# A change to a kernel

A Trainium2 kernel in Tile. Each change is traced through the code before it is run; then its result is given, and at the end why.

## The inputs

From the reference program:

~~~python
D_MODEL = 1024
BATCH = 1
SEQ = 2048
DEPTH = 2
N_MEM = 256
N_MIXERS = 2
N_A = (DEPTH + 1) // 2
N_B = DEPTH // 2
MIX_WIDTH = D_MODEL
MEM_HEADS = 4
MEM_HEAD_DIM = MIX_WIDTH // 4 // MEM_HEADS
MEM_WIDTH = MEM_HEADS * MEM_HEAD_DIM
MIXER_WIDTH = MIX_WIDTH - MEM_WIDTH
GLA_HEADS = 4
GLA_DV = MIXER_WIDTH // GLA_HEADS
GLA_DK = GLA_DV // 2
GLA_HK = GLA_HEADS * GLA_DK
GLA_GATE_RANK = 16
GLA_GATE_TAU = 16.0
GLA_CHUNK = 64
GLA_IN = 2 * GLA_HK + MIXER_WIDTH + GLA_GATE_RANK + MEM_WIDTH + MIX_WIDTH
DIL_GROUPS = ((128, 1), (512, 4), (2048, 16))
DIL_HEADS = 6
DIL_HEAD_DIM = MIXER_WIDTH // DIL_HEADS
DIL_IN = len(DIL_GROUPS) * 3 * MIXER_WIDTH + MEM_WIDTH + MIX_WIDTH
ROPE_THETA = 500000.0
ROPE_DIM = DIL_HEAD_DIM // 4
NORM_EPS = 1e-6
kernel_name = "hybrid_gla_dilated_memxattn"
_drawn_inputs = setup_inputs
def setup_inputs(seed: int = 0) -> dict:
    key = jax.random.key(seed)
    ks = jax.random.split(key, 16)
    f32 = jnp.float32
    nrm = lambda k, shape, scale: jax.random.normal(k, shape, f32) * scale
    return {
        "x": nrm(ks[0], (BATCH, SEQ, D_MODEL), 1.0),
        "mem": nrm(ks[1], (BATCH, N_MEM, D_MODEL), 1.0),
        "mem_norm_w": 1.0 + nrm(ks[2], (D_MODEL,), 0.02),
        "norm_w": 1.0 + nrm(ks[3], (DEPTH, D_MODEL), 0.02),
        "w_memkv": nrm(ks[4], (DEPTH, D_MODEL, 2 * MEM_WIDTH), D_MODEL ** -0.5),
        "w_out": nrm(ks[5], (DEPTH, MIX_WIDTH, D_MODEL), MIX_WIDTH ** -0.5),
        "w_in_a": nrm(ks[6], (N_A, D_MODEL, GLA_IN), D_MODEL ** -0.5),
        "w_gate_up": nrm(ks[7], (N_A, GLA_GATE_RANK, GLA_HK), GLA_GATE_RANK ** -0.5),
        "b_gate": nrm(ks[8], (N_A, GLA_HK), 0.1),
        "gla_norm_w": 1.0 + nrm(ks[9], (N_A, GLA_DV), 0.02),
        "w_in_b": nrm(ks[10], (N_B, D_MODEL, DIL_IN), D_MODEL ** -0.5),
        "final_norm_w": 1.0 + nrm(ks[11], (D_MODEL,), 0.02),
    }
def setup_inputs(seed=0):
    import zlib
    import numpy as np
    out = dict(_drawn_inputs(seed))
    spreads = {}
    factors = {'mem_norm_w': 8.0,
     'norm_w': 3.057,
     'b_gate': 2.872,
     'gla_norm_w': 5.984,
     'final_norm_w': 2.829}
    for name, (base, spread) in spreads.items():
        noise = np.random.default_rng([zlib.crc32(name.encode()), seed]).standard_normal(out[name].shape)
        drawn = base * np.exp(spread * noise) if base else spread * noise
        out[name] = __import__('jax').numpy.asarray(drawn.astype(out[name].dtype))
    for name, factor in factors.items():
        out[name] = (out[name] * factor).astype(out[name].dtype)
    return out
~~~

## The kernel

This version passes the check below. Parts that the changes do not touch are left out, as marked.

~~~python
import math
from contextlib import ExitStack
import concourse.bass as bass
import concourse.tile as tile
from concourse import mybir
F32 = mybir.dt.float32
F32R = mybir.dt.float32r
F16 = mybir.dt.float16
BF16 = mybir.dt.bfloat16
I32 = mybir.dt.int32
AF = mybir.ActivationFunctionType
ALU = mybir.AluOpType
AX = mybir.AxisListType
P = 128
T = 2048
D = 1024
KT = 8
NB = 16
EPS = 1e-6
HA = 4
DK = 96
DV = 192
NMEM = 256
SQ = 2.0 ** -16
SP = 2.0 ** 14
NEG = -3.0e38
GROUPS = ((1, 16), (4, 4), (16, 1))
SWAP = [(i + 16) % 32 for i in range(32)]
def trunk(ctx, tc, a, out):
    nc = tc.nc
    PE, V, A, G, SY = nc.tensor, nc.vector, nc.scalar, nc.gpsimd, nc.sync
    uid = [0]
    def tl(pool, shape, dt, tag):
        uid[0] += 1
        return pool.tile(shape, dt, name=f"{tag}_{uid[0]}", tag=tag)
    def pool(name, bufs=1, side="left", space=None):
        kw = {"space": space} if space is not None else {"side": side}
        return tc.tile_pool(name=name, bufs=bufs, **kw)
    PS = bass.MemoryType.PSUM
    ps_mm = ctx.enter_context(pool("ps_mm", 2, space=PS))
    ps_tr = ctx.enter_context(pool("ps_tr", 2, space=PS))
    ps_g = ctx.enter_context(pool("ps_g", 2, space=PS))
    ps_o = ctx.enter_context(pool("ps_o", 1, space=PS))
    ps_x = ctx.enter_context(pool("ps_x", 1, space=PS))
    dram = ctx.enter_context(pool("dram", 1, space=bass.MemoryType.DRAM))
    cp = ctx.enter_context(pool("const", 1))
    sp = ctx.enter_context(pool("small", 4))
    stg = ctx.enter_context(pool("stg", 1))
    def bank(p_):
        return tl(p_, [P, 512], F32, p_.name)
    def cload(name, shape, dt=F32, src=None):
        t = tl(cp, shape, dt, name)
        SY.dma_start(t, a[name] if src is None else src)
        return t
    A.preload_act_table_set("natural_log_exp_and_others")
# ... lines 56 to 62 left out
    def col(n=1):
        ncol[0] += n
        return cols[:, ncol[0] - n:ncol[0]]
# ... lines 66 to 73 left out
    def bcast_row(ap, n):
        return bass.AP(tensor=ap.tensor, offset=ap.offset, ap=[[0, P], [1, n]])
    def pow2(dst_s, dst_inv, src, lo, target):
        e = tl(sp, [P, 1], F32, "p2e")
        V.tensor_scalar(out=e, in0=src, scalar1=lo, scalar2=None, op0=ALU.max)
        V.tensor_scalar(out=e.bitcast(I32), in0=e.bitcast(I32), scalar1=0x7F800000,
                        scalar2=None, op0=ALU.bitwise_and)
        V.tensor_scalar(out=dst_inv, in0=e, scalar1=1.0 / target, scalar2=None, op0=ALU.mult)
        V.reciprocal(dst_s, dst_inv)
    def colsum(src):
        t = bank(ps_tr)
        PE.matmul(t[:, 0:1], ones, src, start=True, stop=True)
        return t[:, 0:1]
    def load_w(wt, srcs, n, invh, staging, tag, cps, dve_sq=False):
        raw = tl(staging, [P, KT, n], F32, tag)
        for c0, ap in srcs:
# ... lines 90 to 94 left out
        for i in range(2):
            hv = raw[:, 4 * i:4 * i + 4, :]
            jv = wt[:, 1, 4 * i:4 * i + 4, :].bitcast(BF16)
            if dve_sq and i == 1:
                V.tensor_tensor_reduce(out=jv, in0=hv, in1=hv, scale=1.0, scalar=0.0, op0=ALU.mult,
                                       op1=ALU.add, accum_out=rm[:, i:i + 1])
            else:
                A.activation(out=jv, in_=hv, func=AF.Square, accum_out=rm[:, i:i + 1])
        tot = bank(cps)[:, 0:1]
        for i in range(2):
            PE.matmul(tot, ones, rm[:, i:i + 1], start=i == 0, stop=i == 1)
        s = tl(sp, [P, 1], F32, "ws")
        A.activation(out=s, in_=tot, func=AF.Ln, bias=tiny)
        A.activation(out=s, in_=s, func=AF.Exp, scale=-0.5, bias=lscale)
        V.tensor_scalar(out=s.bitcast(I32), in0=s.bitcast(I32), scalar1=0x7F800000, scalar2=None,
                        op0=ALU.bitwise_and)
        inv = col()
        V.reciprocal(inv, s)
        for i in range(2):
            ks = slice(4 * i, 4 * i + 4)
            A.activation(out=wt[:, 0, ks], in_=raw[:, ks], func=AF.Copy, scale=s)
            V.scalar_tensor_tensor(out=wt[:, 1, ks], in0=raw[:, ks], scalar=s, in1=wt[:, 0, ks],
                                   op0=ALU.mult, op1=ALU.subtract)
        if invh is not None:
            V.tensor_tensor(out=inv, in0=inv, in1=invh, op=ALU.mult)
        return inv
    def load_w256(ap, invh, wpool, spool=None, cps=None):
        wt = tl(wpool, [P, 2, KT, 256], F16, "w")
        return wt, load_w(wt, [(0, ap)], 256, invh, spool or stg, "stg", cps or ps_tr)
    def rstd_of(ss, n, dim):
        t = tl(sp, [P, n], F32, f"rs{n}")
        A.activation(out=t, in_=ss, func=AF.Ln, scale=1.0 / dim, bias=eps)
        A.activation(out=t, in_=t, func=AF.Exp, scale=-0.5)
        return t
    def rowss(x, junkp):
        j = tl(junkp, [P, D], BF16, "e")
        ss = tl(sp, [P, 1], F32, "ss")
        A.activation(out=j, in_=x, func=AF.Square, accum_out=ss)
        return ss
    def split_T(src, n, emit):
        for k0 in range(0, n, 4):
            k1 = min(k0 + 4, n)
            t = bank(ps_tr)
            for k in range(k0, k1):
                PE.transpose(t[:, (k - k0) * P:(k - k0 + 1) * P], src[:, k * P:(k + 1) * P], ident)
            emit(k0, k1, t[:, :(k1 - k0) * P])
    def mm3(o, sh, sl, mh, ml, first, last):
        PE.matmul(o, sh, mh, start=first, stop=False)
        PE.matmul(o, sh, ml, start=False, stop=False)
        PE.matmul(o, sl, mh, start=False, stop=last)
    def proj(o, hT, wt, c0, n):
        for k in range(KT):
            mm3(o, hT[:, 0, k, :], hT[:, 1, k, :], wt[:, 0, k, c0:c0 + n], wt[:, 1, k, c0:c0 + n],
                k == 0, k == KT - 1)
    def mem_kv(i, memT, spools):
# ... lines 150 to 155 left out
        for j, w in ((0, wk), (1, wv)):
            t = bank(ps_mm)
            for m in range(2):
                for k in range(KT):
                    ms = slice(m * P, (m + 1) * P)
                    PE.matmul(t[:, m * 256:(m + 1) * 256], w[:, k, ms] if j == 0 else memT[:, k, ms],
                              memT[:, k, :] if j == 0 else w[:, k, :], start=k == 0, stop=k == KT - 1)
            rm = tl(sp, [P, 1], F32, "rm")
            V.tensor_reduce(out=rm, in_=t, axis=AX.X, op=ALU.max, apply_absolute_value=True)
            tot = colsum(rm)
            s = tl(sp, [P, 1], F32, "ws")
# ... lines 167 to 184 left out
        V.tensor_scalar(out=sc, in0=iq, scalar1=invs[0], scalar2=0.125 / SQ, op0=ALU.mult, op1=ALU.mult)
        ov = col()
        V.tensor_scalar(out=ov, in0=invs[1], scalar1=1.0 / SP, scalar2=None, op0=ALU.mult)
        return kk, kl, vm, sc, neg_of(sc), ov
    def split_qm(t, wk):
        q2 = tl(wk, [P, 4, 2, 64], F16, "qm")
        tv = t.rearrange("p (h d) -> p h d", h=4)
        A.activation(out=q2[:, :, 0, :], in_=tv, func=AF.Copy, scale=SQ)
        V.scalar_tensor_tensor(out=q2[:, :, 1, :], in0=tv, scalar=SQ, in1=q2[:, :, 0, :], op0=ALU.mult,
                               op1=ALU.subtract)
        return q2
    def mem_scores(mem, q2, wk, tg):
# ... lines 197 to 199 left out
        for j in range(4):
            PE.transpose(t[:, j * P:(j + 1) * P], q2[:, j].rearrange("p a d -> p (a d)"), id16)
        V.tensor_copy(qmT, t[:, :512])
        den = tl(sp, [P, 4], F32, "mden")
        mx = tl(sp, [P, 4], F32, "mmx")
        ps = []
        for hh in range(2):
            s = bank(ps_g)
            for jj in range(2):
                j = hh * 2 + jj
                o = s[:, jj * 256:(jj + 1) * 256]
                PE.matmul(o, qmT[:, j * P:(j + 1) * P], kk[:, j, :], start=True, stop=False)
                PE.matmul(o, qmT[0:64, j * P:(j + 1) * P], kl[:, j, :], start=False, stop=True)
            m2 = mx[:, hh * 2:hh * 2 + 2]
            V.tensor_reduce(out=m2, in_=s.rearrange("p (a b) -> p a b", a=2), axis=AX.X, op=ALU.max)
# ... lines 215 to 222 left out
    def mem_pv(mem, sd, om, po):
        kk, kl, vm, sc, nsc, ov = mem
        ps, den = sd
        o = bank(po)
        ov2 = o.rearrange("p (a n) -> p a n", a=2)
        for hh in range(2):
            pt = ps[hh].bitcast(F16).rearrange("p (a n) -> p a n", a=2)
            def emit2(k0, k1, t, pt=pt):
                A.activation(out=pt[:, 0, :], in_=t, func=AF.Copy, scale=SP)
                V.scalar_tensor_tensor(out=pt[:, 1, :], in0=t, scalar=SP, in1=pt[:, 0, :], op0=ALU.mult,
                                       op1=ALU.subtract)
            split_T(ps[hh], 4, emit2)
            for jj in range(2):
                j = hh * 2 + jj
                for m in range(2):
                    ts = slice((jj * 2 + m) * P, (jj * 2 + m + 1) * P)
                    vs = slice(m * 256 + j * 64, m * 256 + (j + 1) * 64)
                    PE.matmul(ov2[:, :, j * 64:(j + 1) * 64], pt[:, 0, ts], vm[:, :, vs], start=m == 0,
                              stop=False)
                    PE.matmul(ov2[:, 0, j * 64:(j + 1) * 64], pt[:, 1, ts], vm[:, 0, vs], start=False,
                              stop=m == 1)
        V.reciprocal(den, den)
        V.tensor_scalar(out=den, in0=den, scalar1=ov, scalar2=None, op0=ALU.mult)
        A.activation(out=om, in_=o[:, 256:512], func=AF.Copy)
        V.tensor_tensor(out=om, in0=o[:, 0:256], in1=om, op=ALU.add)
        omv = om.rearrange("p (h d) -> p h d", h=4)
        V.tensor_tensor(out=omv, in0=omv, in1=den.unsqueeze(2).to_broadcast([P, 4, 64]), op=ALU.mult)
    def silu(ps, n, inv, neg, dst, wk):
        e = tl(wk, [P, 512], F32, "e")
        for c0 in range(0, n, 512 if len(inv) == 1 else 256):
            j = c0 // 256
            w = min(n, 512) if len(inv) == 1 else 256
            V.tensor_scalar(out=e[:, c0:c0 + w], in0=ps[:, c0:c0 + w], scalar1=neg[j], scalar2=87.0,
                            op0=ALU.mult, op1=ALU.min)
        A.activation(out=e[:, :n], in_=e[:, :n], func=AF.Exp)
        A.activation(out=e[:, :n], in_=e[:, :n], func=AF.Ln, bias=one1)
        A.activation(out=e[:, :n], in_=e[:, :n], func=AF.Exp, scale=-1.0)
        for c0 in range(0, n, 512 if len(inv) == 1 else 256):
            j = c0 // 256
            w = min(n, 512) if len(inv) == 1 else 256
            V.scalar_tensor_tensor(out=dst[:, c0:c0 + w], in0=ps[:, c0:c0 + w], scalar=inv[j],
                                   in1=e[:, c0:c0 + w], op0=ALU.mult, op1=ALU.mult)
    def neg_of(inv):
        t = col()
        V.tensor_scalar(out=t, in0=inv, scalar1=-1.0, scalar2=None, op0=ALU.mult)
        return t
    x, w_in_a, w_in_b = a["x"], a["w_in_a"], a["w_in_b"]
    hT_d = [tl(dram, [P, 2, KT, P], F16, f"hTd{b}") for b in range(NB)]
    og_d = [tl(dram, [P, 768], F32, f"ogd{b}") for b in range(NB)]
    x1_d = tl(dram, [T, D], F32, "x1d")
    o_d = [[tl(dram, [P, T], F32, f"od{h}_{g}") for g in range(3)] for h in range(6)]
# ... lines 274 to 280 left out
    sga = pa_ctx.enter_context(pool("sga", 1))
    cn = pa_ctx.enter_context(pool("cn", 1))
    def norm_w_scaled(i, p_, apply=True):
        nwb = tl(p_, [P, D], F32, f"nwb{i}")
        SY.dma_start(nwb, bcast_row(a["norm_w"][i], D))
        m = tl(sp, [P, 1], F32, "rm")
        V.tensor_reduce(out=m, in_=nwb, axis=AX.X, op=ALU.max, apply_absolute_value=True)
        s = tl(sp, [P, 1], F32, "ws")
        inv = col()
        pow2(s, inv, m, 2.0 ** -20, 2.0 ** 9)
        if not apply:
            s0 = col()
            V.tensor_copy(s0, s)
            return nwb, inv, s0
        V.tensor_scalar(out=nwb, in0=nwb, scalar1=s, scalar2=None, op0=ALU.mult)
        return nwb, inv
    with ExitStack() as c1:
        k1 = c1.enter_context(pool("k1", 2, "right"))
        k2 = c1.enter_context(pool("k2", 1, "right"))
        k0 = c1.enter_context(pool("k0", 1, "right"))
        w1 = c1.enter_context(pool("w1", 1, "right"))
        s1 = c1.enter_context(pool("s1", 1, "right"))
        def load_x(b):
            xt = tl(k1, [P, D], F32, "x")
            SY.dma_start(xt, x[b * P:(b + 1) * P, :])
            return xt
        def lw1(c0, n, spool, tag="stg"):
            wt = tl(w1, [P, 2, KT, n], F16, f"w1_{c0}")
            return wt, load_w(wt, [(0, w_in_a[:, c0:c0 + n])], n, invh0, spool, tag, ps_x, c0 != 1280)
        xts = {0: load_x(0)}
        nw0, invh0, sh0 = norm_w_scaled(0, k0, False)
        def ga(b):
            xt = xts.pop(b)
            if b > 0 and b + 1 < NB:
                xts[b + 1] = load_x(b + 1)
            r = rstd_of(rowss(xt, k2), 1, D)
            V.scalar_tensor_tensor(out=xt, in0=xt, scalar=r, in1=nw0, op0=ALU.mult, op1=ALU.mult)
            hT = tl(k1, [P, 2, KT, P], F16, "hT")
            def emit(k0, k1_, t):
                hi = hT[:, 0, k0:k1_, :].rearrange("p k n -> p (k n)")
                A.activation(out=hi, in_=t, func=AF.Copy, scale=sh0)
                V.scalar_tensor_tensor(out=hT[:, 1, k0:k1_, :].rearrange("p k n -> p (k n)"), in0=t,
                                       scalar=sh0, in1=hi, op0=ALU.mult, op1=ALU.subtract)
            split_T(xt, KT, emit)
            SY.dma_start(hT_d[b], hT)
            return hT
        wv2, iv2 = lw1(1280, 272, s1)
        hs = [ga(0)]
        xts[1] = load_x(1)
        hs.append(ga(1))
        wv0, iv0 = lw1(768, 256, stg)
        wv1, iv1 = lw1(1024, 256, sga)
# ... lines 333 to 336 left out
        for j, i_ in ((0, iq0), (1, iqk)):
            V.tensor_scalar(out=iqs[:, j:j + 1], in0=i_, scalar1=DK ** -0.5, scalar2=None, op0=ALU.mult)
        wraw = tl(k0, [96, 384], F32, "wraw")
        G.memset(wraw, 0.0)
        for r0 in (0, 32, 64):
            SY.dma_start(wraw[r0:r0 + 16, :], a["w_gate_up"])
            if r0 != 32:
                SY.dma_start(wraw[r0 + 16:r0 + 17, :], a["b_gate"])
        gnw = tl(k2, [P, DV], F32, "gnw")
        SY.dma_start(gnw, bcast_row(a["gla_norm_w"][0], DV))
        bmix = col()
        V.tensor_reduce(out=bmix, in_=gnw, axis=AX.X, op=ALU.max, apply_absolute_value=True)
        wgu = tl(k0, [96, 384], F32R, "wgu")
        A.activation(out=wgu, in_=wraw, func=AF.Copy)
        V.tensor_tensor(out=wgu[64:96, :], in0=wraw[64:96, :], in1=wgu[64:96, :].bitcast(F32),
                        op=ALU.subtract)
        gls = []
        for i in range(2):
            t = tl(k0, [P, 96], F32R, f"gl{i}")
            G.memset(t.bitcast(F32), 0.0)
            G.memset(t[:, 16:17].bitcast(F32), 1.0)
            G.memset(t[:, 80:81].bitcast(F32), 1.0)
            gls.append(t)
        tr2 = tl(k0, [P, 2, P], F32, "tr2")
        SY.dma_start(tr2[:, 0], a["tri"])
        SY.dma_start(tr2[:, 1], a["rev"])
        tr3 = tl(k0, [P, 2, P], F32R, "tr3")
        V.tensor_copy(tr3, tr2)
        tri, rev = tr3[:, 0], tr3[:, 1]
        ind = tl(k0, [P, 2], F32, "ind")
        SY.dma_start(ind, a["ind"])
        cmask = tl(k2, [P, P], I32, "cmask")
        SY.dma_start(cmask, a["cmask"])
        ATs = []
        for i in range(2):
            t = tl(k2, [P, 512], F32, f"AT{i}")
            G.memset(t, 0.0)
            ATs.append(t)
        S = tl(k1, [DK, HA, DV], F32, "S")
        G.memset(S, 0.0)
        def pre_a(b, hT):
            v = tl(k1, [P, 768], F32, "v")
            p0 = bank(ps_mm)
            proj(p0[:, :272], hT, wv2, 0, 272)
            gl = gls[b % 2]
            A.activation(out=gl[:, 0:16], in_=p0[:, 256:272], func=AF.Copy, scale=iv2)
            V.scalar_tensor_tensor(out=gl[:, 32:48], in0=p0[:, 256:272], scalar=iv2,
                                   in1=gl[:, 0:16].bitcast(F32), op0=ALU.mult, op1=ALU.subtract)
            V.tensor_copy(gl[:, 64:80], gl[:, 0:16].bitcast(F32))
            A.activation(out=v[:, 512:768], in_=p0[:, :256], func=AF.Copy, scale=iv2)
            t = bank(ps_tr)
            PE.transpose(t[:96, :P], gl.bitcast(F32), ident)
            glT = tl(k2, [96, P], F32R, "glT")
            V.tensor_copy(glT, t[:96, :P])
            z = bank(ps_g)
            PE.matmul(z[:, :384], glT, wgu, start=True, stop=True)
            la = tl(k2, [P, 384], F32, "la")
            A.activation(out=la, in_=z[:, :384], func=AF.Abs)
            A.activation(out=la, in_=la, func=AF.Exp, scale=-1.0)
            A.activation(out=la, in_=la, func=AF.Ln, bias=one1)
            V.scalar_tensor_tensor(out=la, in0=z[:, :384], scalar=0.0, in1=la, op0=ALU.min,
                                   op1=ALU.subtract)
            bb = bank(ps_g)
            lah = tl(k2, [P, 384], F32R, "lah")
            lal = tl(k2, [P, 384], F32R, "lal")
            A.activation(out=lah, in_=la, func=AF.Copy)
            V.tensor_tensor(out=lal, in0=la, in1=lah.bitcast(F32), op=ALU.subtract)
            PE.matmul(bb[:, :384], tri, lah, start=True, stop=False)
            PE.matmul(bb[:, :384], tri, lal, start=False, stop=True)
            eb = tl(k1, [P, 384], F32, "eb")
            enb = tl(k1, [P, 384], F32, "enb")
            elb = tl(k1, [P, 384], F32, "elb")
            A.activation(out=enb, in_=bb[:, :384], func=AF.Exp, scale=-1.0)
            A.activation(out=eb, in_=bb[:, :384], func=AF.Exp)
            br = bank(ps_g)
            PE.matmul(br[:, :384], rev, lah, start=True, stop=False)
            PE.matmul(br[:, :384], rev, lal, start=False, stop=True)
            for h in range(HA):
                PE.matmul(br[:DK, 384 + 2 * h:386 + 2 * h], la[:, h * DK:(h + 1) * DK], ind, start=True, stop=True)
            A.activation(out=elb, in_=br[:, :384], func=AF.Exp)
            dec = tl(k1, [DK, 8], F32, "dec")
            A.activation(out=dec, in_=br[:DK, 384:392], func=AF.Exp)
            return hT, (v, eb, enb, elb, dec)
        def pre_b(hT, r):
            v = r[0]
            p1 = bank(ps_mm)
            proj(p1[:, 0:256], hT, wv0, 0, 256)
            A.activation(out=v[:, 0:256], in_=p1[:, 0:256], func=AF.Copy, scale=iv0)
            proj(p1[:, 256:512], hT, wv1, 0, 256)
            A.activation(out=v[:, 256:512], in_=p1[:, 256:512], func=AF.Copy, scale=iv1)
        def scaled(dst, ps, inv):
            V.scalar_tensor_tensor(out=dst, in0=ps, scalar=inv, in1=dst, op0=ALU.mult, op1=ALU.mult)
        def pre_c(hT, r):
            v, eb, enb, elb, dec = r
            p2 = bank(ps_mm)
            proj(p2[:, 0:256], hT, wk1, 0, 256)
            scaled(enb[:, 128:384], p2[:, 0:256], ik1)
            scaled(elb[:, 128:384], p2[:, 0:256], ik1)
        def pre_d(hT, r):
            v, eb, enb, elb, dec = r
            p3 = bank(ps_mm)
            proj(p3[:, 256:512], hT, wqk, 0, 256)
            scaled(enb[:, 0:128], p3[:, 384:512], iqk)
            scaled(elb[:, 0:128], p3[:, 384:512], iqk)
            scaled(eb[:, 256:384], p3[:, 256:384], iqs[:, 1:2])
            proj(p3[:, 0:256], hT, wq0, 0, 256)
            scaled(eb[:, 0:256], p3[:, 0:256], iqs[:, 0:1])
        def gla(b, r, S):
            v, eb, enb, elb, dec = r
            dv = dec.rearrange("p (h c) -> p h c", c=2)
            d0 = dv[:, :, 0:1].to_broadcast([DK, HA, P])
            def heads(t):
                return t.rearrange("p (h n) -> p h n", h=HA)
            t = bank(ps_tr)
            for h in range(HA):
                PE.transpose(t[:DK, h * P:(h + 1) * P], enb[:, h * DK:(h + 1) * DK], ident)
            kT = tl(k1, [DK, 512], F32, "kT")
            A.activation(out=kT, in_=t[:DK, :], func=AF.Copy)
            t = bank(ps_tr)
            for h in range(HA):
                PE.transpose(t[:DK, h * P:(h + 1) * P], eb[:, h * DK:(h + 1) * DK], ident)
            qT = tl(k1, [DK, 512], F32, "qT")
            A.activation(out=qT, in_=t[:DK, :], func=AF.Copy)
            qs = tl(k1, [DK, 512], F32, "qs")
            V.tensor_tensor(out=heads(qs), in0=heads(t[:DK, :]), in1=d0, op=ALU.mult)
            Sn = tl(k1, [DK, HA, DV], F32, "S")
            for hp in range(2):
                t = bank(ps_g)
                for h in (2 * hp, 2 * hp + 1):
                    PE.matmul(t[:DK, (h % 2) * DV:(h % 2 + 1) * DV], elb[:, h * DK:(h + 1) * DK],
                              v[:, h * DV:(h + 1) * DV], start=True, stop=True)
                for h in (2 * hp, 2 * hp + 1):
                    V.scalar_tensor_tensor(out=Sn[:, h, :], in0=S[:, h, :], scalar=dec[:, 2 * h + 1:2 * h + 2],
                                           in1=t[:DK, (h % 2) * DV:(h % 2 + 1) * DV], op0=ALU.mult, op1=ALU.add)
            am = bank(ps_g)
            for h in range(HA):
                hs_ = slice(h * P, (h + 1) * P)
                PE.matmul(am[:, hs_], kT[:, hs_], qT[:, hs_], start=True, stop=True)
            AT = ATs[b % 2]
            V.copy_predicated(heads(AT), cmask.unsqueeze(1).to_broadcast([P, HA, P]), heads(am))
            ob = [bank(ps_o), bank(ps_x)]
            for h in range(HA):
                o = ob[h // 2][:, (h % 2) * DV:(h % 2 + 1) * DV]
                PE.matmul(o, AT[:, h * P:(h + 1) * P], v[:, h * DV:(h + 1) * DV], start=True, stop=False)
                PE.matmul(o, qs[:, h * P:(h + 1) * P], S[:, h, :], start=False, stop=True)
            ss = tl(sp, [P, 4], F32, "ss4")
            oj = tl(k2, [P, DV], BF16, "oj")
            for h in range(HA):
                A.activation(out=oj, in_=ob[h // 2][:, (h % 2) * DV:(h % 2 + 1) * DV], func=AF.Square,
                             accum_out=ss[:, h:h + 1])
            r4 = rstd_of(ss, 4, DV)
            og = tl(k1, [P, 768], F32, "og")
            for h in range(HA):
                V.scalar_tensor_tensor(out=og[:, h * DV:(h + 1) * DV],
                                       in0=ob[h // 2][:, (h % 2) * DV:(h % 2 + 1) * DV],
                                       scalar=r4[:, h:h + 1], in1=gnw, op0=ALU.mult, op1=ALU.mult)
            SY.dma_start(og_d[b], og)
            return Sn
        pres = {}
        for b in range(2):
            pres[b] = pre_a(b, hs[b])
        for f in (pre_b, pre_c, pre_d):
            for b in range(2):
                f(*pres[b])
        w2 = []
        wo = []
        for b in range(NB):
            S = gla(b, pres.pop(b)[1], S)
            hT = ga(b + 2) if b + 2 < NB else None
            if hT is not None:
                pres[b + 2] = pre_a(b + 2, hT)
                for f in (pre_b, pre_c, pre_d):
                    f(*pres[b + 2])
            if b == 1:
                memT = tl(s1, [P, KT, NMEM], F32, "stg")
                mnw = tl(wp, [P, D], F32, "w")
                SY.dma_start(mnw, bcast_row(a["mem_norm_w"], D))
                mts = tl(sga, [P, 2, D], F32, "stg")
                for m in range(2):
                    mt = mts[:, m, :]
                    SY.dma_start(mt, a["mem"][m * P:(m + 1) * P, :])
                    r = rstd_of(rowss(mt, k2), 1, D)
                    V.scalar_tensor_tensor(out=mt, in0=mt, scalar=r, in1=mnw, op0=ALU.mult, op1=ALU.mult)
                    def emit(k0_, k1_, t, m=m):
                        V.tensor_copy(memT[:, k0_:k1_, m * P:(m + 1) * P], t.rearrange("p (k n) -> p k n", n=P))
                    split_T(mt, KT, emit)
                kvi = [mem_kv(i, memT, (stg, sga)) for i in range(2)]
            if 2 <= b < 7:
                c0 = 1552 if b == 2 else 1808 + (b - 3) * 256
                w2.append(load_w256(w_in_a[:, c0:c0 + 256], invh0, wp, stg if b % 2 else sga))
    ch = ctx.enter_context(ExitStack())
    h2p = ch.enter_context(pool("h2p", 1, "right"))
    h2T = tl(h2p, [P, 2, KT, T], F16, "h2T")
    with ExitStack() as c2:
        wo_p = c2.enter_context(pool("wo", 1, "right"))
        k1 = c2.enter_context(pool("a2k1", 2, "right"))
        k2 = c2.enter_context(pool("a2k2", 1, "right"))
        nw1, invh1 = norm_w_scaled(1, cn)
        wqm, iqm = w2[0]
        gneg = [neg_of(i) for _, i in w2[1:]]
        mem0 = load_mem(0, ca, kvi[0], iqm)
        V.tensor_scalar(out=bmix, in0=bmix, scalar1=14.0, scalar2=None, op0=ALU.mult)
        bv = tl(sp, [P, 1], F32, "rm")
        V.tensor_scalar(out=bv, in0=kvi[0][1], scalar1=2.0 ** 14, scalar2=None, op0=ALU.mult)
        V.tensor_tensor(out=bmix, in0=bv, in1=bmix, op=ALU.max)
        def a2_q(b):
            hT = tl(k1, [P, 2, KT, P], F16, "hT")
            SY.dma_start(hT, hT_d[b])
            pq = bank(ps_mm)
            proj(pq[:, :256], hT, wqm, 0, 256)
            qm = split_qm(pq[:, :256], k2)
            om = tl(k1, [P, 256], F32, "om")
            mem_pv(mem0, mem_scores(mem0, qm, k2, ("qmT", "mp", "mpt")), om, ps_g)
            return hT, om
        def a2_gate(hT):
            sg = tl(k1, [P, D], F32, "sg")
            for gh in range(2):
                pg = bank(ps_mm)
                for j in range(2):
                    proj(pg[:, j * 256:(j + 1) * 256], hT, w2[1 + gh * 2 + j][0], 0, 256)
                silu(pg, 512, [w2[1 + gh * 2 + j][1] for j in range(2)],
                     gneg[gh * 2:gh * 2 + 2], sg[:, gh * 512:(gh + 1) * 512], k2)
            gm = tl(sp, [P, 1], F32, "gm")
            V.tensor_reduce(out=gm, in_=sg, axis=AX.X, op=ALU.max, apply_absolute_value=True)
            V.tensor_tensor(out=gm, in0=gm, in1=bmix, op=ALU.mult)
            st = tl(sp, [P, 1], F32, "stok")
            it = tl(sp, [P, 1], F32, "itok")
            pow2(st, it, gm, 2.0 ** -40, 2.0 ** 14)
            return sg, st, it
        def a2_branch(b, om, sg, st):
            og = tl(k2, [P, 768], F32, "og")
            SY.dma_start(og, og_d[b])
            V.scalar_tensor_tensor(out=sg[:, 0:768], in0=og, scalar=st, in1=sg[:, 0:768], op0=ALU.mult,
                                   op1=ALU.mult)
            V.scalar_tensor_tensor(out=sg[:, 768:1024], in0=om, scalar=st, in1=sg[:, 768:1024], op0=ALU.mult,
                                   op1=ALU.mult)
            bT = tl(k2, [P, 2, KT, P], F16, "bT")
            def emit(k0, k1_, t):
                hi = bT[:, 0, k0:k1_, :].rearrange("p k n -> p (k n)")
                A.activation(out=hi, in_=t, func=AF.Copy)
                V.tensor_tensor(out=bT[:, 1, k0:k1_, :].rearrange("p k n -> p (k n)"), in0=t, in1=hi,
                                op=ALU.subtract)
            split_T(sg, KT, emit)
            return bT
        def a2_out(b, bT, it):
            cj = tl(sp, [P, 4], F32, "cj")
            V.tensor_scalar(out=cj, in0=iwo, scalar1=it, scalar2=None, op0=ALU.mult)
            xt = tl(k1, [P, D], F32, "x")
            SY.dma_start(xt, x[b * P:(b + 1) * P, :])
            for gh in range(2):
                po = bank((ps_o, ps_x)[gh])
                for j in range(2):
                    jj = gh * 2 + j
                    proj(po[:, j * 256:(j + 1) * 256], bT, wo[jj][0], 0, 256)
                    V.scalar_tensor_tensor(out=xt[:, jj * 256:(jj + 1) * 256], in0=po[:, j * 256:(j + 1) * 256],
                                           scalar=cj[:, jj:jj + 1], in1=xt[:, jj * 256:(jj + 1) * 256],
                                           op0=ALU.mult, op1=ALU.add)
            SY.dma_start(x1_d[b * P:(b + 1) * P, :], xt)
            return xt
        def a2_h2(b, xt):
            r = rstd_of(rowss(xt, k2), 1, D)
            xn = tl(k1, [P, D], F32, "sg")
            V.scalar_tensor_tensor(out=xn, in0=xt, scalar=r, in1=nw1, op0=ALU.mult, op1=ALU.mult)
            def emit(k0, k1_, t):
                tv = t.rearrange("p (k n) -> p k n", n=P)
                hi = h2T[:, 0, k0:k1_, b * P:(b + 1) * P]
                A.activation(out=hi, in_=tv, func=AF.Copy)
                V.tensor_tensor(out=h2T[:, 1, k0:k1_, b * P:(b + 1) * P], in0=tv, in1=hi, op=ALU.subtract)
            split_T(xn, KT, emit)
        hT, om = a2_q(0)
# ... lines 607 to 614 left out
        xt = None
        for b in range(NB):
            bT = a2_branch(b, om, gt[0], gt[1])
            it = gt[2]
            if b + 1 < NB:
                hT, om = a2_q(b + 1)
                gt = a2_gate(hT)
# ... lines 622 to 624 left out
            xt = xo
        a2_h2(NB - 1, xt)
    pa_ctx.close()
    turn = [0]
    def mm_bank():
        turn[0] += 1
        return bank(ps_x if turn[0] % 3 == 0 else ps_mm)
    def vblk(t, g, j):
        nph, nb = GROUPS[g]
        return t.rearrange("p (l f) -> p f l", f=nph)[:, j // nb, (j % nb) * P:(j % nb + 1) * P]
    def perm(t, g):
        return t if g == 0 else t.rearrange("p (l f) -> p f l", f=GROUPS[g][0])
    def gdst(t, g, c):
        if g == 0:
            return t[:, c * 512:(c + 1) * 512]
        f = GROUPS[g][0]
        n = 512 // f
        return t.rearrange("p (f l) -> p f l", f=f)[:, :, c * n:(c + 1) * n]
# ... lines 643 to 657 left out
    def wbase(u):
        return u[1] * 2304 + u[0] * 256
    def load_qk(u, cps=None):
        base = wbase(u)
        wq, iq = load_w256(w_in_b[:, base:base + 256], invh1, wp, None, cps)
        wk, ik = load_w256(w_in_b[:, base + 768:base + 1024], invh1, wp, None, cps)
        sc = col()
        V.tensor_scalar(out=sc, in0=iq, scalar1=ik, scalar2=(128.0 ** -0.5) / (SQ * SQ), op0=ALU.mult,
                        op1=ALU.mult)
        return wq, wk, sc, neg_of(sc)
    def load_v(u, cps=None):
        base = wbase(u)
        wv, iv = load_w256(w_in_b[:, base + 1536:base + 1792], invh1, wp, None, cps)
        f = col()
        V.tensor_scalar(out=f, in0=iv, scalar1=1.0 / (SQ * SP), scalar2=None, op0=ALU.mult)
        fsc[u] = f
        return wv
# ... lines 675 to 693 left out
    def proj_qk(u, i, w_):
        g = u[1]
        qk = []
        for w, nm in ((w_[0], "q"), (w_[1], "k")):
            dst = tl(qp, [P, 2, T], F16, nm)
            qk.append(dst)
            for c in range(4):
                cs = slice(c * 512, (c + 1) * 512)
                t = mm_bank()
                for k in range(KT):
# ... lines 704 to 712 left out
                V.tensor_tensor(out=t[0:32, :], in0=t[0:32, :], in1=rc, op=ALU.mult)
                V.tensor_tensor(out=t[0:32, :], in0=t[0:32, :], in1=sw, op=ALU.add)
                hi = gdst(dst[:, 0, :], g, c)
                A.activation(out=hi, in_=perm(t, g), func=AF.Copy, scale=SQ)
# ... lines 717 to 719 left out
    def attend(u, i, qk, vts, w_):
        hp, g = u
        sc, nsc = w_[2], w_[3]
        nph, nb = GROUPS[g]
        h = hp * 2 + i
        q, k_ = qk
        st = tl(sp, [P, 32], F32, "st")
        for j4 in range(4):
            ob = bank(ps_o)
            for j2 in range(2):
                js = [j4 * 4 + j2 * 2, j4 * 4 + j2 * 2 + 1]
                s = bank(ps_g)
                mx = tl(sp, [P, 2], F32, "mx")
                pm = tl(bk, [P, 512], F32, "pm")
                ws = []
                for jj, j in enumerate(js):
                    w = 2 if j % nb > 0 else 1
                    ws.append(w)
                    o = s[:, jj * 256:jj * 256 + w * P]
                    qs = slice(j * P, (j + 1) * P)
                    ks = slice((j + 1 - w) * P, (j + 1) * P)
                    mm3(o, q[:, 0, qs], q[:, 1, qs], k_[:, 0, ks], k_[:, 1, ks], True, True)
                    V.tensor_tensor_reduce(out=pm[:, jj * 256:jj * 256 + w * P], in0=o,
                                           in1=masks["mw" if w == 2 else "mf"], scale=1.0,
                                           scalar=NEG, op0=ALU.add, op1=ALU.max,
                                           accum_out=mx[:, jj:jj + 1])
                V.tensor_scalar(out=st[:, js[0]:js[0] + 2], in0=mx, scalar1=nsc, scalar2=None, op0=ALU.mult)
                pt = bank(ps_tr)
                slot = 0
                slots = []
                for jj, j in enumerate(js):
# ... lines 751 to 754 left out
                    for hf in range(w):
                        PE.transpose(pt[:, slot * P:(slot + 1) * P], p_[:, hf * P:(hf + 1) * P], ident)
                        slots.append((jj, hf, slot))
                        slot += 1
# ... lines 759 to 764 left out
                for jj, hf, sl in slots:
                    kb = js[jj] - ws[jj] + 1 + hf
                    if ws == [2, 2] and sl == 2:
                        runs[-1][2] += 1
                    else:
                        runs.append([kb, sl, 1, js[jj] % 4])
                if len(runs) == 3 and ws == [2, 2]:
                    runs = [runs[0], runs[2], runs[1]]
                for r_, (kb, sl, n, j) in enumerate(runs):
                    vt = vts[kb // 8]
                    cs = slice(sl * P, (sl + n) * P)
                    mm3(ob[:, j * P:(j + n) * P], vt[:, 0, kb % 8, i * P:(i + 1) * P],
                        vt[:, 1, kb % 8, i * P:(i + 1) * P], ptf[:, 0, cs], ptf[:, 1, cs],
                        j2 == 0 and r_ == 0, j2 == 1 and r_ == len(runs) - 1)
            osb = tl(gk, [P, 512], F32, "osb")
            V.tensor_copy(osb, ob)
            SY.dma_start(o_d[h][g][:, j4 * 512:(j4 + 1) * 512], osb)
        t = bank(ps_tr)
        PE.transpose(t[:32, :P], st, ident)
        stT = tl(gk, [32, P], F32, "stT")
        n = 16 // nph
        V.tensor_copy(stT.rearrange("p (r l) -> p r l", r=n), t[:32, :P].rearrange("p (l r) -> p r l", r=n))
        for s_ in range(2):
            rows = stT[s_ * 16:(s_ + 1) * 16, :].rearrange("p (r l) -> p r l", r=n)
            dv = st_d[h][s_, g, :].rearrange("(r f b l) -> f b r l", r=n, f=nph, b=nb)
            for p_ in range(nph if g == 1 else 1):
                if g == 0:
                    SY.dma_start(dv[0], rows)
                elif g == 1:
                    SY.dma_start(dv[p_], rows[p_ * 4:(p_ + 1) * 4])
                else:
                    SY.dma_start(st_d[h][s_, g, :].rearrange("(q l) -> q l", q=16),
                                 stT[s_ * 16:(s_ + 1) * 16, :])
    def gate_prep(hp):
        nm = tl(gk, [32, 3, P], F32, "nm")
        dn = tl(gk, [32, 3, P], F32, "dn")
        for i in range(2):
            for s_, t in ((0, nm), (1, dn)):
                SY.dma_start(t[i * 16:(i + 1) * 16], st_d[hp * 2 + i][s_].rearrange("g (q l) -> q g l", q=16))
        mn = tl(gk, [32, P], F32, "mn")
        V.tensor_tensor(out=mn, in0=nm[:, 0, :], in1=nm[:, 1, :], op=ALU.min)
        V.tensor_tensor(out=mn, in0=mn, in1=nm[:, 2, :], op=ALU.min)
# ... lines 807 to 809 left out
        V.tensor_tensor(out=dn, in0=dn, in1=nm, op=ALU.mult)
        V.tensor_tensor(out=mn, in0=dn[:, 0, :], in1=dn[:, 1, :], op=ALU.add)
        V.tensor_tensor(out=mn, in0=mn, in1=dn[:, 2, :], op=ALU.add)
        V.reciprocal(mn, mn)
        for g in range(3):
            V.scalar_tensor_tensor(out=nm[:, g, :], in0=nm[:, g, :], scalar=fsc[hp, g][0:32, :], in1=mn,
                                   op0=ALU.mult, op1=ALU.mult)
        for i in range(2):
            fv = f_d[hp * 2 + i].rearrange("c g (q l) -> g q c l", q=16)
            for g in range(3):
                SY.dma_start(fv[g], nm[i * 16:(i + 1) * 16, g, :].rearrange("q (c l) -> q c l", c=4))
    def gate_mm(w_, c, i, ep):
        wg, ig, ng = w_
        t = mm_bank()
        for k in range(KT):
            mm3(t, wg[:, 0, k, i * P:(i + 1) * P], wg[:, 1, k, i * P:(i + 1) * P],
                h2T[:, 0, k, c * 512:(c + 1) * 512], h2T[:, 1, k, c * 512:(c + 1) * 512],
                k == 0, k == KT - 1)
        sg = tl(bk, [P, 512], F32, "sg")
        silu(t, 512, [ig], [ng], sg, ep)
        return sg
    def gate_item(hp, w_, c, i, ep):
        h = hp * 2 + i
        cs = slice(c * 512, (c + 1) * 512)
        sg = gate_mm(w_, c, i, ep)
        fb = tl(gk, [P, 3, 16, 32], F32, "fb")
# ... lines 836 to 844 left out
        V.tensor_tensor(out=fb[:, 0], in0=og[:, 0, :].rearrange("p (l q) -> p q l", q=16),
                        in1=fb[:, 0], op=ALU.mult)
# ... lines 847 to 849 left out
        acc = fb[:, 0]
        V.tensor_tensor(out=acc, in0=acc, in1=fb[:, 1], op=ALU.add)
        V.tensor_tensor(out=acc, in0=acc, in1=fb[:, 2], op=ALU.add)
        sv = sg.rearrange("p (l q) -> p q l", q=16)
        V.tensor_tensor(out=sv, in0=acc, in1=sv, op=ALU.mult)
        SY.dma_start(br_d[h][:, cs], sg)
    def load_gate(c0):
        wt, inv = load_w256(w_in_b[:, c0:c0 + 256], invh1, wp)
        return wt, inv, neg_of(inv)
    def mem_q(mk, w_, p_):
        wm, im = w_
        u = slice(p_ * P, (p_ + 1) * P)
        t = mm_bank()
        for k in range(KT):
            mm3(t[:, :256], h2T[:, 0, k, u], h2T[:, 1, k, u], wm[:, 0, k, :], wm[:, 1, k, :],
                k == 0, k == KT - 1)
        return split_qm(t[:, :256], mk)
    def mem_out(onats, sg, c, pr):
        t2 = bank(ps_tr)
        for p_ in range(4):
            PE.transpose(t2[:, p_ * P:(p_ + 1) * P], onats[p_ // 2][:, p_ % 2, pr * P:(pr + 1) * P], ident)
        V.tensor_tensor(out=sg, in0=t2, in1=sg, op=ALU.mult)
        SY.dma_start(br_d[6 + pr][:, c * 512:(c + 1) * 512], sg)
    units = [(hp, g) for hp in range(3) for g in range(3)]
    wv = load_v(units[0], ps_g)
    wqk = load_qk(units[0], ps_g)
    vts = proj_v(units[0], wv)
    qk = proj_qk(units[0], 0, wqk)
    for n, u in enumerate(units):
        last = n == len(units) - 1
        wold = wqk
        if not last:
            wqk = load_qk(units[n + 1])
        else:
            gw = load_gate(7424)
            gw2 = load_gate(7680)
        if u == (1, 0) or last:
            gate_prep(0 if u == (1, 0) else 1)
        def items_of(lo, hi):
            if u == (1, 0) or last:
                for it in range(lo, hi):
                    gate_item(0 if u == (1, 0) else 1, gw, it // 2, it % 2, gk)
        attend(u, 0, qk, vts, wold)
        if last:
            items_of(0, 2)
        qk = proj_qk(u, 1, wold)
        if last:
            items_of(2, 3)
        if not last:
            if u == (1, 0):
                gw = load_gate(7168)
            wv = load_v(units[n + 1])
        else:
            wm = load_w256(w_in_b[:, 6912:7168], invh1, wp)
            wg = load_gate(7936)
        attend(u, 1, qk, vts, wold)
        if not last:
            items_of(0, 2)
        else:
            items_of(3, 8)
        if not last:
            qk = proj_qk(units[n + 1], 0, wqk)
            items_of(2, 4)
# ... lines 913 to 920 left out
    def load_wo(j, raw, hi, lo):
        SY.dma_start(raw, a["w_out"][1, :, j * 256:(j + 1) * 256].rearrange("(k p) n -> p k n", p=P))
        A.activation(out=hi, in_=raw, func=AF.Copy)
        V.tensor_tensor(out=lo, in0=raw, in1=hi.bitcast(F32), op=ALU.subtract)
        wh.append(hi)
        wl.append(lo)
    WSH = [P, KT, 256]
# ... lines 928 to 931 left out
    def mem_a(p_):
        return mem_scores(mem1, mem_q(mk, wm, p_), mk, ("qmT", "mp", "mpt"))
    sd = mem_a(0)
    for p_ in range(NB):
        c = p_ // 4
        if p_ % 4 == 0:
            onats[c] = [tl(bk, [P, 2, 256], F32, ("pm", "pt")[c % 2]) for _ in range(2)]
        sn = mem_a(p_ + 1) if p_ + 1 < NB else None
        if p_ < len(items):
            kind, ic, ii = items[p_]
            if kind == "g":
                gate_item(2, gw2, ic, ii, mk)
            else:
                mem_out(onats[ic], gate_mm(wg, ic, ii, mk), ic, ii)
        if p_ == NB - 1:
            sgs = [gate_mm(wg, 3, ii, mk) for ii in range(2)]
        mem_pv(mem1, sd, onats[c][(p_ % 4) // 2][:, p_ % 2, :], ps_o)
        sd = sn
        if p_ == 3:
# ... lines 951 to 956 left out
    with ExitStack() as c5:
        x1v = x1_d.rearrange("(b p) d -> b p d", p=P)
        ov = out.rearrange("(b p) d -> b p d", p=P)
        def load_b(p_):
            u = slice(p_ * P, (p_ + 1) * P)
            bx = tl(wp, [P, 2, D], F32, "w")
            br = bx[:, 0, :].rearrange("p (k n) -> p k n", k=KT)
            for k in range(KT):
                SY.dma_start(br[:, k, :], br_d[k][:, u])
            SY.dma_start(bx[:, 1, :], x1v[p_])
            bhl = tl(wp, [P, 2, KT, P], F32R, "w")
            bh, bl = bhl[:, 0], bhl[:, 1]
            A.activation(out=bh, in_=br, func=AF.Copy)
            V.tensor_tensor(out=bl, in0=br, in1=bh.bitcast(F32), op=ALU.subtract)
            return bx[:, 1, :], bh, bl
# ... lines 972 to 976 left out
        SY.dma_start(fw, bcast_row(a["final_norm_w"], D))
        for p_ in range(NB):
            xt, bh, bl = nxt
            if p_ + 1 < NB:
                nxt = load_b(p_ + 1)
            for hf in range(2):
                t = mm_bank()
                cs = slice(hf * 512, (hf + 1) * 512)
                for j in range(2):
                    jj = hf * 2 + j
                    for k in range(KT):
                        mm3(t[:, j * 256:(j + 1) * 256], bh[:, k, :], bl[:, k, :], wh[jj][:, k, :],
                            wl[jj][:, k, :], k == 0, k == KT - 1)
                V.tensor_tensor(out=xt[:, cs], in0=t, in1=xt[:, cs], op=ALU.add)
            r = rstd_of(rowss(xt, gk), 1, D)
            V.scalar_tensor_tensor(out=xt, in0=xt, scalar=r, in1=fw, op0=ALU.mult, op1=ALU.mult)
            SY.dma_start(ov[p_], xt)
def _constants():
# ... lines 995 to 1002 left out
    c["ind"] = ((i[:, None] // 64) <= np.arange(2)[None, :]).astype(f) / f(16)
    c["cmask"] = (i[:, None] <= i[None, :]).astype(np.int32)
    half = 16
    inv = f(500000.0) ** (-np.arange(half, dtype=f) / f(half))
# ... lines 1007 to 1011 left out
    def mask(qt, kt):
        d = qt[:, None] - kt[None, :]
        return np.where((d >= 0) & (d <= P), f(0), f(NEG)).astype(f)
# ... lines 1015 to 1017 left out
_INS = {
    "x": (T, D), "mem": (NMEM, D), "mem_norm_w": (D,), "norm_w": (2, D), "w_memkv": (2, D, 512),
    "w_out": (2, D, D), "w_in_a": (D, 2832), "w_gate_up": (16, 384), "b_gate": (1, 384),
    "gla_norm_w": (1, DV), "w_in_b": (D, 8192), "final_norm_w": (D,),
}
def kernel(**inputs):
    import numpy as np
    import concourse.bacc as bacc
    from concourse.bass_utils import run_bass_kernel_spmd
    nc = bacc.Bacc("TRN2", target_bir_lowering=False, num_devices=1)
    arrays, aps = {}, {}
    data = {n: np.ascontiguousarray(np.asarray(inputs[n])).reshape(s) for n, s in _INS.items()}
    data.update(_constants())
    for n, v in data.items():
        arrays[f"in_{n}"] = v
        aps[n] = nc.dram_tensor(f"in_{n}", v.shape, mybir.dt.from_np(v.dtype), kind="ExternalInput").ap()
    out = nc.dram_tensor("out_0", (T, D), F32, kind="ExternalOutput").ap()
    with tile.TileContext(nc, schedule_with_timeline_sim=True) as tc, ExitStack() as ctx:
        trunk(ctx, tc, aps, out)
    r = run_bass_kernel_spmd(nc, [arrays], core_ids=[0])
    return r.results[0]["out_0"].reshape(1, T, D)
~~~

## The check

Each version is built for the chip and then run in the instruction-level simulator with its race detector on. The run must end, and the outputs must be finite and agree with the reference within bounds. A version can fail by a data race, a semaphore race, a deadlock, NaN or inf, wrong values, a read of memory that it has not written, or a refusal by the build. The simulator fills memory that was never written with NaN and refuses most reads of bytes that still belong to an earlier tile. Tile gives a tile its slot at its first write; tiles of one tag take their slots in the order in which the code first writes them, while other ready work may be reordered; a deadlock over slots is found when the kernel is built.

## Change 1, to the kernel above

~~~diff
--- before.py
+++ after.py
@@ -459,15 +459,6 @@
             A.activation(out=qT, in_=t[:DK, :], func=AF.Copy)
             qs = tl(k1, [DK, 512], F32, "qs")
             V.tensor_tensor(out=heads(qs), in0=heads(t[:DK, :]), in1=d0, op=ALU.mult)
-            Sn = tl(k1, [DK, HA, DV], F32, "S")
-            for hp in range(2):
-                t = bank(ps_g)
-                for h in (2 * hp, 2 * hp + 1):
-                    PE.matmul(t[:DK, (h % 2) * DV:(h % 2 + 1) * DV], elb[:, h * DK:(h + 1) * DK],
-                              v[:, h * DV:(h + 1) * DV], start=True, stop=True)
-                for h in (2 * hp, 2 * hp + 1):
-                    V.scalar_tensor_tensor(out=Sn[:, h, :], in0=S[:, h, :], scalar=dec[:, 2 * h + 1:2 * h + 2],
-                                           in1=t[:DK, (h % 2) * DV:(h % 2 + 1) * DV], op0=ALU.mult, op1=ALU.add)
             am = bank(ps_g)
             for h in range(HA):
                 hs_ = slice(h * P, (h + 1) * P)
@@ -479,6 +470,15 @@
                 o = ob[h // 2][:, (h % 2) * DV:(h % 2 + 1) * DV]
                 PE.matmul(o, AT[:, h * P:(h + 1) * P], v[:, h * DV:(h + 1) * DV], start=True, stop=False)
                 PE.matmul(o, qs[:, h * P:(h + 1) * P], S[:, h, :], start=False, stop=True)
+            Sn = tl(k1, [DK, HA, DV], F32, "S")
+            for hp in range(2):
+                t = bank(ps_g)
+                for h in (2 * hp, 2 * hp + 1):
+                    PE.matmul(t[:DK, (h % 2) * DV:(h % 2 + 1) * DV], elb[:, h * DK:(h + 1) * DK],
+                              v[:, h * DV:(h + 1) * DV], start=True, stop=True)
+                for h in (2 * hp, 2 * hp + 1):
+                    V.scalar_tensor_tensor(out=Sn[:, h, :], in0=S[:, h, :], scalar=dec[:, 2 * h + 1:2 * h + 2],
+                                           in1=t[:DK, (h % 2) * DV:(h % 2 + 1) * DV], op0=ALU.mult, op1=ALU.add)
             ss = tl(sp, [P, 4], F32, "ss4")
             oj = tl(k2, [P, DV], BF16, "oj")
             for h in range(HA):
@@ -507,7 +507,7 @@
                 pres[b + 2] = pre_a(b + 2, hT)
                 for f in (pre_b, pre_c, pre_d):
                     f(*pres[b + 2])
-            if b == 1:
+            if b == 10:
                 memT = tl(s1, [P, KT, NMEM], F32, "stg")
                 mnw = tl(wp, [P, D], F32, "w")
                 SY.dma_start(mnw, bcast_row(a["mem_norm_w"], D))
~~~

### Trace

1. Hunks in order.
   - Hunk 1 removes the state update (`Sn`, tag "S" of `k1`; two `ps_g` banks; reads `elb`, `v`, `S`, `dec`) from before `am`.
   - Hunk 2 puts the same lines back after the four output matmul pairs and before `ss`.
   - Hunk 3 changes `if b == 1` to `if b == 10`. That moves `memT` (`s1` "stg"), `mnw` (`wp` "w"), `mts` (`sga` "stg") and both `mem_kv` calls past the loads under `if 2 <= b < 7`.

2. Hunks 1 and 2, values. Does any output matmul now read the wrong state? `PE.matmul(o, qs..., S[:, h, :], start=False, stop=True)` reads the parameter `S`, and the update writes a separate tile, `Sn`. At b=0, `S` is the memset tile and `Sn` takes the second "S" slot. At b=1, `Sn` needs the first slot, whose readers all belong to b=0. At b=15 the returned tile is unused. The values do not change.

3. Hunks 1 and 2, banks. `ps_g` has two slots. The order was t, t, am and is now am, t, t. `am` is released after `copy_predicated`, and each `t` after its two vector operations. Neither needs a later bank of that tag. `ob` holds `ps_o` and `ps_x`, which the update does not use. The two regions of one `t` are matmuls with `start=True, stop=True` in disjoint columns 0:192 and 192:384, so clearing the bank's bits leaves the first result's data alone. No fault arises.

4. Hunk 3, staging tiles. `s1` "stg" was last used by the `wv2` load or another setup load, all before the loop. `sga` "stg" serves the w2 loads at even b greater than 2 and b=2 uses `stg if b % 2 else sga`, hence `sga` too: b=2, 4, 6 use `sga`, b=3, 5 use `stg`. Each raw tile dies when its load ends, so at b=10 both are free. No cycle here.

5. Hunk 3, tag "w" of `wp`. Before: `mnw` was first written at b=1, its last reader was the m=1 normalisation, and w2 followed at b=2..6. After: b=2 writes w2[0] (column 1552), b=3..6 write w2[1..4] (columns 1808, 2064, 2320, 2576). Five "w" tiles are held when b=10 reaches `mnw = tl(wp, [P, D], F32, "w")` and its DMA, a sixth.

6. When are those five released? `wqm, iqm = w2[0]` is read by `a2_q(b)` for all 16 blocks, and w2[1..4] by `a2_gate` for all blocks. Their last readers are in the a2 phase at b=15, so none is free at b=10.

7. Could those readers run first, out of code order? `a2_q` calls `mem_pv(mem0, mem_scores(mem0, ...))`, with `mem0 = load_mem(0, ca, kvi[0], iqm)`. `kvi` comes from `mem_kv(i, memT, ...)`, `memT` from the transposes of `mt`, and `mt` from the operation with `in1=mnw`. Also `bmix` takes `kvi[0][1]`, and `st` scales every gated branch. If the slots number five, `mnw` waits for w2, and w2's release waits for data derived from `mnw`: a closed cycle.

8. How many slots has `wp`? Its creation is in the left-out lines 274 to 280. Printed uses give bounds: w2 keeps 5 alive. Units keep 2 (wold) plus 2 (next), then 4 at the end (gw, gw2, wm, wg); the final phase keeps 4. So five suffice everywhere printed, and the old `mnw` position fits five.

9. Would a sixth fit? A "w" slot is 2·8·256·2 = 8192 bytes. Rough phase-one total per partition:
   - `k1` two sets of x 4, hT 4, v 3, eb/enb/elb 4.5, kT/qT/qs 6, S 3, og 3 = 27.5, giving 55 KiB.
   - `k2` about 13 and `k0` about 10.
   - `w1` 8.5 + 5·8 = 48.5.
   - `s1` 8.5, `stg` 8, `sga` 8.
   - `wp` at five slots 40.

   That sum is 191 KiB, before the `cn` weight row (4), the memory tiles and the constants. About 208 KiB is usable. A sixth slot brings it to 199 plus those unseen tiles, which leaves almost no space. The exact total cannot be formed, but five is far likelier. If `mem_kv` also draws from `wp` (left out), the need grows.

10. Weighing. The reordered state update is harmless. The moved block asks for a "w" slot while five live w2 tiles depend on its own result. With five slots this fails on every schedule, at build time, before any value is computed. The residual doubt is the unseen `bufs` of `wp`. Forecast: a deadlock over slots.

Verdict before the run: it deadlocks (chance of passing: 10 in 100).

### Result

The version deadlocked.

~~~text
DeadlockException: Deadlock detected!
Tile w_627_3949 (needed by I-3950, InstDMACopy from kernel.py::513) is waiting for a slot of tag 'w' of pool 'wpa' (bufs=5); all of that tag's slots are held by w_289_1632, w_333_1929, w_377_2226, w_421_2523, w_465_2820.
Tile stg_652_4056 (needed by I-4057, InstDMACopy from kernel.py::151) is waiting for a slot of tag 'stg' of pool 'stg' (bufs=1); all of that tag's slots are held by stg_639_3992.
Tile stg_640_3994 (needed by I-3995, InstDMACopy from kernel.py::153) is waiting for a slot of tag 'stg' of pool 'sga' (bufs=1); all of that tag's slots are held by stg_628_3951.
Tile x_719_4455 (needed by I-4456, InstDMACopy from kernel.py::305) is waiting for a slot of tag 'x' of pool 'k1' (bufs=2); all of that tag's slots are held by x_602_3729, x_680_4178.
If the tiles on a line above must be live at the same time, raise bufs= for their tag or give some of them another tag.
  line 1035, in kernel: with tile.TileContext(nc, schedule_with_timeline_sim=True) as tc, ExitStack() as ctx:
~~~

## Trying a fix

Steps 5 to 7 found this. Line one of the message confirms `bufs=5` in pool `wpa`: `w_627_3949`, the `mnw` load, waits for five held w2 tiles. The `stg` and `x` waits are downstream. The mended `mnw` uses `cn`'s "nwb1" slot, printed, equally large and idle until phase a2.

~~~diff
--- before.py
+++ after.py
@@ -510,5 +510,5 @@
             if b == 10:
                 memT = tl(s1, [P, KT, NMEM], F32, "stg")
-                mnw = tl(wp, [P, D], F32, "w")
+                mnw = tl(cn, [P, D], F32, "nwb1")
                 SY.dma_start(mnw, bcast_row(a["mem_norm_w"], D))
                 mts = tl(sga, [P, 2, D], F32, "stg")
~~~

The tag "w" then carries only the five w2 tiles. `norm_w_scaled(1, cn)` takes "nwb1" afterwards, once both normalisations have read `mnw`, and they do not depend on `nw1`, so no new cycle forms. Both tiles are [P, D] F32, so the pool does not grow. The staging slots are free after b=6. The risk left is a transient "w" tile in the unprinted part of `mem_kv`; its lasting results cannot sit there, since the first version fitted five. Chance of passing: 90 in 100.

The patched version deadlocked.

~~~text
DeadlockException: Deadlock detected!
Tile x_719_4455 (needed by I-4456, InstDMACopy from kernel.py::305) is waiting for a slot of tag 'x' of pool 'k1' (bufs=2); all of that tag's slots are held by x_602_3729, x_680_4178.
Tile stg_836_5212 (needed by I-5213, InstDMACopy from kernel.py::93) is waiting for a slot of tag 'stg' of pool 'stg' (bufs=1); all of that tag's slots are held by stg_652_4056.
Tile w_641_3996 (needed by I-4024, InstActivation from kernel.py::170) is waiting for a slot of tag 'w' of pool 'wpa' (bufs=5); all of that tag's slots are held by w_289_1632, w_333_1929, w_377_2226, w_421_2523, w_465_2820.
Tile ps_mm_655_4061 (needed by I-4062, InstMatmult from kernel.py::161) is waiting for a slot of tag 'ps_mm' of pool 'ps_mm' (bufs=2); all of that tag's slots are held by ps_mm_642_3997, ps_mm_647_4026.
[cut]
~~~

### A second try, on top of the first

The first patch cured the `mnw` wait but fell short: the fault of step 7 has a second member. Now `w_641_3996` (line 170) waits for tag "w" of `wpa`, `bufs=5`, held by the same five w2 tiles. Numbers 639 and 640 are the raw tiles of the first `mem_kv` call, and 642 is its `ps_mm` bank, so 641 is a tile which that call takes, likely in left-out line 154 or 155. The second call likely takes 654. The w2 tiles await `mem0`, hence the first `mem_kv` call, hence 641. The waits of `ps_mm_655`, `stg_836` and `x_719` are likely downstream. The message is cut. Hunk 3 put the block behind the w2 loads. The repair must put it ahead of them again; starting w2 at b=10 does so and leaves the block at b=10, touching no unprinted line.

~~~diff
--- before.py
+++ after.py
@@ -522,6 +522,6 @@
                     split_T(mt, KT, emit)
                 kvi = [mem_kv(i, memT, (stg, sga)) for i in range(2)]
-            if 2 <= b < 7:
-                c0 = 1552 if b == 2 else 1808 + (b - 3) * 256
+            if 10 <= b < 15:
+                c0 = 1552 if b == 10 else 1808 + (b - 11) * 256
                 w2.append(load_w256(w_in_a[:, c0:c0 + 256], invh0, wp, stg if b % 2 else sga))
     ch = ctx.enter_context(ExitStack())
~~~

The memory block at b=10 stands ahead of the five loads, as in the passing version, so both `mem_kv` calls find "w" slots. The columns stay 1552, 1808, 2064, 2320 and 2576, and the parity still gives `sga` first. The loads end at b=14, before `w2` is read. No tile is added or enlarged. What remains is a wait between these late loads and the unprinted setup of the next phase, which looks unlikely. Chance of passing: 93 in 100.

The patched version passed the check.

The pass confirms that starting the w2 loads at b=10 cures the fault, in the simulator and not on a chip. The late `Sn` and the block at b=10 stay; the loads at b=2 to 6 are given up. Against "carries only the five w2 tiles", `w_641` also has that tag. "The repair must put it ahead of them again" is too strong: at b=5 only three w2 tiles would be held. Lines 154 and 155 were guessed. No run shows whether moving `mnw` is still needed.

## Why change 1 failed

The rule that decides is the slot rule: first writes of one tag keep code order, and a slot is freed only after its tile's last access, read or write. The trace found one member of the cycle, `mnw`. The first patched run shows another: `mem_kv` itself takes a tile of tag "w", first written at line 170. Moving `mnw` to another pool therefore left the cycle whole, since any block tile of that tag must find a slot besides the held w2 tiles.

`a2_gate` adds a second tie to the one through `mem0`: its `sg` tiles are freed only after `st` has scaled them, and `st` needs `bmix`, which takes `kvi[0][1]`.

The line `if b == 1:` protected both requests. The block took its slots before the first w2 load, and its readers finished without any w2 tile, so the slots could pass on to w2.

On a chip. The build stops while the instructions are being ordered, so no program exists and nothing reaches a chip.

The trace in hindsight. The forecast was right, and steps 5 to 7 decided it. The bounds of step 8 count no tile of `mem_kv`; step 9 allowed for one with "If `mem_kv` also draws from `wp` (left out), the need grows", and the first patched run bears that out.

Step 8 rested on left-out lines: it treated `wp` as one pool in every phase, while the message names it `wpa`, so the later uses may belong to another pool. Step 9's "five is far likelier" was a guess; `bufs=5` settles it. The patched version, which keeps the late `Sn`, supports steps 2 and 3.

To carry over. When a block that borrows slots of a shared tag is moved later in a loop, count the tiles of that tag already alive at the new place, count every request of the block, those inside its helpers included, and check whether the last readers of the live tiles depend on what the block produces.
